# A change to a kernel

A Trainium2 kernel in raw Bass. Each change is traced through the code before it is run; then its result is given, and at the end why.

## The inputs

From the reference program:

~~~python
D_MODEL = 1024
BATCH = 1
SEQ = 2048
DEPTH = 1
DEC_BATCH = 8
DEC_SEQ = 1
PAST_LEN = 4096
PAGE_SIZE = 128
GLA_HEADS = 4
GLA_DV = D_MODEL // 2 // GLA_HEADS
GLA_DK = GLA_DV // 2
GLA_WIDTH = GLA_HEADS * GLA_DV
GLA_KWIDTH = GLA_HEADS * GLA_DK
GLA_RANK = 16
GLA_TAU = 16.0
GLA_CHUNK = 64
SWA_HEADS = 8
SWA_HD = 64
SWA_KV_HEADS = 2
SWA_GROUP = SWA_HEADS // SWA_KV_HEADS
SWA_WIDTH = SWA_HEADS * SWA_HD
SWA_KVWIDTH = SWA_KV_HEADS * SWA_HD
WINDOW = 128
MIX_WIDTH = GLA_WIDTH + SWA_WIDTH
EPS = 1e-6
NEG_INF = -1e30
SPLITS = (GLA_KWIDTH, GLA_KWIDTH, GLA_WIDTH, GLA_WIDTH, GLA_RANK,
          SWA_WIDTH, SWA_KVWIDTH, SWA_KVWIDTH, SWA_WIDTH)
IN_WIDTH = sum(SPLITS)
SPLIT_POINTS = [int(o) for o in np.cumsum(SPLITS)[:-1]]
kernel_name = "hymba_gla_swa_sink_step"
_drawn_inputs = setup_inputs
def setup_inputs(seed: int = 0) -> dict:
    key = jax.random.key(seed)
    ks = jax.random.split(key, 16)
    w_buf = min(WINDOW, PAST_LEN)
    f32 = jnp.float32
    return {
        "x_prompt": jax.random.normal(ks[0], (BATCH, SEQ, D_MODEL), f32),
        "x_sample": jax.random.normal(ks[1], (DEC_BATCH, DEC_SEQ, D_MODEL), f32),
        "state_gla": 0.5 * jax.random.normal(ks[2], (DEPTH, DEC_BATCH, GLA_HEADS, GLA_DK, GLA_DV), f32),
        "cache_win_k": jax.random.normal(ks[3], (DEPTH, DEC_BATCH, w_buf, SWA_KV_HEADS, SWA_HD), f32),
        "cache_win_v": jax.random.normal(ks[4], (DEPTH, DEC_BATCH, w_buf, SWA_KV_HEADS, SWA_HD), f32),
        "norm_in": 1.0 + 0.01 * jax.random.normal(ks[5], (DEPTH, D_MODEL), f32),
        "w_in": jax.random.normal(ks[6], (DEPTH, D_MODEL, IN_WIDTH), f32) * D_MODEL ** -0.5,
        "w_gate_up": jax.random.normal(ks[7], (DEPTH, GLA_RANK, GLA_KWIDTH), f32) * GLA_RANK ** -0.5,
        "b_gate": 0.1 * jax.random.normal(ks[8], (DEPTH, GLA_KWIDTH), f32),
        "gla_norm": 1.0 + 0.01 * jax.random.normal(ks[9], (DEPTH, GLA_DV), f32),
        "attn_sinks": 0.5 * jax.random.normal(ks[10], (DEPTH, SWA_HEADS), f32),
        "w_out": jax.random.normal(ks[11], (DEPTH, MIX_WIDTH, D_MODEL), f32) * MIX_WIDTH ** -0.5,
        "norm_f": 1.0 + 0.01 * jax.random.normal(ks[12], (D_MODEL,), f32),
    }
def setup_inputs(seed=0):
    import zlib
    import numpy as np
    out = dict(_drawn_inputs(seed))
    spreads = {}
    factors = {'norm_in': 3.645, 'gla_norm': 40.334, 'attn_sinks': 64.0, 'norm_f': 33.31}
    for name, (base, spread) in spreads.items():
        noise = np.random.default_rng([zlib.crc32(name.encode()), seed]).standard_normal(out[name].shape)
        drawn = base * np.exp(spread * noise) if base else spread * noise
        out[name] = __import__('jax').numpy.asarray(drawn.astype(out[name].dtype))
    for name, factor in factors.items():
        out[name] = (out[name] * factor).astype(out[name].dtype)
    return out
~~~

## The kernel

This version passes the check below. Parts that the changes do not touch are left out, as marked.

~~~python
from contextlib import ExitStack
import concourse.bass as bass
from concourse import mybir
F32 = mybir.dt.float32
F16 = mybir.dt.float16
BF16 = mybir.dt.bfloat16
I32 = mybir.dt.int32
ALU = mybir.AluOpType
ACT = mybir.ActivationFunctionType
AX = mybir.AxisListType
P = 128
D = 1024
DT = D // P
SEQ = 2048
NT = SEQ // P
NS = 8
EPS = 1e-6
TAU = 16.0
HG, DK, DV = 4, 64, 128
FT = HG * DK // P
KVH, GRP, HD = 2, 4, 64
RANK = 16
STACK = 64 + RANK
GROUPS = [("gqk", 512), ("sq", 512), ("sklow", 272), ("gv", 512), ("gg", 512), ("sg", 512)]
COL = {}
_c = 0
for _name, _n in GROUPS:
    COL[_name] = _c
    _c += _n
IN_W = _c
OUT_GROUPS = 2
NG = len(GROUPS) + OUT_GROUPS
# ... lines 33 to 48 left out
class Tile:
    def __init__(self, off, j=None):
        self.off, self.j = off, j
# ... lines 52 to 58 left out
    def static(self):
        return self.j is None
    @property
    def tokens(self):
# ... lines 63 to 66 left out
class Events:
    def __init__(self, sem, names):
        self.sem, self.names = sem, names
    def at(self, name, t):
        return t.n * len(self.names) + (self.names.index(name) + 1)
    def wait(self, eng, name, t):
        if not (t.static and t.off < 0):
            eng.wait_ge(self.sem, self.at(name, t))
class Ring:
    def __init__(self, banks, full, freed, order, tail=None, head=None, last=None):
        self.banks, self.full, self.freed, self.order = banks, full, freed, order
# ... lines 78 to 88 left out
    def bank(self, name, t):
        if self._in_head(t):
            return self.banks[self.head.index((name, t.off)) % 2]
        return self.banks[(len(self.order) * t.p + self._index(name, t)) % 2]
    def wait_full(self, eng, name, t):
        if self._in_head(t):
            eng.wait_ge(self.full, self.head.index((name, t.off)) + 1)
        else:
            eng.wait_ge(self.full, t.n * len(self.order) + (self._index(name, t) + 1))
    def wait_freed(self, eng, name, t):
        who = dict(self._list(t))[name]
        if self._in_head(t):
            before = self.head[:self.head.index((name, t.off)) + 1]
            eng.wait_ge(self.freed[who], sum(1 for u, _ in before if dict(self.order)[u] == who))
            return
        total = sum(1 for _, w in self.order if w == who)
        rank = [u for u, w in self._list(t) if w == who].index(name) + 1
        eng.wait_ge(self.freed[who], t.n * total + rank)
# ... lines 107 to 118 left out
def bcast(ap, axis, n):
    ap = ap.unsqueeze(axis)
    shape = list(ap.shape)
    shape[axis] = n
    return ap.broadcast_to(shape)
def hymba_step_kernel(nc, xT_d, xq_d, xsT_d, xs_d, w_d, gin_d, gout_d, wgu_d, bg_d, sink_d, normf_d, normfT_d,
                      state_d, kcT_d, vc_d, sinks_s_d, ident_d, tri_d, lvl_d, leafscan_d, band_d, older_d, window_d,
                      y_d, ys_d, Sp_d, kp_d, vp_d, Ss_d, ksT_d, vs_d):
    with ExitStack() as ctx:
        def sb(name, shape, dt=F32):
            return ctx.enter_context(nc.sbuf_tensor(name, shape, dt))
        def sem(name):
            return ctx.enter_context(nc.semaphore(name))
# ... lines 132 to 138 left out
        u_lo = sb("u_lo", [P, 2, DT, P], F16)
# ... lines 140 to 142 left out
        gv = sb("gla_v", [P, 2, HG * DV])
        q16 = sb("win_q_hi_lo", [P, 2, 2, GRP, P], F16)
# ... lines 145 to 164 left out
        gates = part(D)
        PT = part(2 * 2 * 2 * P).bitcast(F16).rearrange("p (s m l h c) -> p s m l h c", s=2, m=2, l=2, h=2)
        assert at[0] == 4096
        EX = part(8 * FT * P).rearrange("p (s f c) -> p s f c", s=8, f=FT)
# ... lines 169 to 181 left out
        ident = sb("ident", [P, P])
# ... lines 183 to 205 left out
        inv = sb("inv_scale", [P, NG])
# ... lines 207 to 215 left out
        banks = [ctx.enter_context(nc.psum_tensor(f"bank{i}", [P, 512], F32)) for i in range(8)]
        accS, accG = banks[6], banks[7]
# ... lines 218 to 237 left out
        init = sem("init_done")
        scored = sem("score_scale")
# ... lines 240 to 247 stand in the diff
                   ("sq", 1), ("gv", 1), ("gg", 0), ("sg", 0), ("gg", 1), ("sg", 1)])
        at_ring = Ring(banks[2:4], sem("attn_full"), {"act": sem("attn_freed_act"), "dve": sem("attn_freed_dve")},
                       [("s0", "dve"), ("s1", "dve"), ("s2", "dve"), ("s3", "dve"),
                        ("leaf0", "dve"), ("leaf1", "dve"), ("L1", "dve"), ("L2", "dve"),
                        ("y0", "dve"), ("y1", "dve")])
        tr = Ring(banks[4:6], sem("turn_full"), {"act": sem("turn_freed_act"), "dve": sem("turn_freed_dve")},
# ... lines 254 to 260 stand in the diff
        z_summed = sem("gate_weight_squares_summed")
        z_dve = sem("gate_scale_steps")
# ... lines 263 to 266 left out
        act_u = Events(sem("act_norm"), ["ssq", "ln", "exp", "hi"])
        dve_u = Events(sem("dve_norm"), ["ms", "n0", "n1", "rstd", "diag", "lo"])
        act_g = Events(sem("act_gla"), ["az", "ez", "l1", "leaf", "E"])
        dve_g = Events(sem("dve_gla"), ["mz", "la", "lc", "scan", "D", "leaf", "Q", "QF", "L16"])
        pool_g = Events(sem("pool_gla"), ["leaf", "D"])
        pool_w = Events(sem("pool_win"), ["gs"])
        win_kept = Events(sem("window_kept"), ["win"])
        dve_w = Events(sem("dve_win"), ["m0", "m1", "m2", "m3", "esi", "den", "rden"])
        act_w = Events(sem("act_win"), ["p0", "p1", "p2", "p3", "es"])
        act_q = Events(sem("act_query_hi"), ["qh"])
        dve_k = Events(sem("dve_key_hi"), ["kh", "gh"])
        act_p = Events(sem("act_probs_hi"), ["h0", "h1", "h2", "h3"])
        dve_p = Events(sem("dve_probs"), ["k0", "k1", "k2", "k3"])
        dve_v = Events(sem("dve_values"), ["vd", "vh", "vl"])
        v_last = sem("last_v")
        pe_pv = Events(sem("pe_pv"), ["pv0", "pv1", "pv2", "pv3"])
        pe_o = Events(sem("pe_gla_out"), ["o"])
        dve_o = Events(sem("dve_out"), ["sg", "amw", "oms", "on0", "on1", "orstd", "gg", "am", "amc", "rsc", "gsc0",
                                        "gsc1", "isc", "hms", "hn0", "hn1", "hr", "y"])
        act_o = Events(sem("act_out"), ["oss", "oln", "oexp", "hi0", "hi1", "hss", "hln", "hexp"])
        kT_in = sem("sample_keys_in")
# ... lines 288 to 299 stand in the diff
            return w_region[:, w_at[0] - n:w_at[0]]
# ... lines 301 to 303 left out
        s_kt = s_early[0:NS, 0:HG * DK]
        s_z = s_early[:, 256:352].rearrange("p (s f b) -> p s f b", s=6, f=FT)
# ... lines 306 to 312 stand in the diff
        s_pT = wpart(NS * 8).rearrange("p (b h) -> p b h", b=NS)
        s_gates = wpart(DT * NS).rearrange("p (d b) -> p d b", d=DT)
        s_og = wpart(DT * NS).rearrange("p (d b) -> p d b", d=DT)
        s_ogh = wpart(DT * NS // 2).bitcast(F16).rearrange("p (d b) -> p d b", d=DT)
        s_ogl = wpart(DT * NS // 2).bitcast(F16).rearrange("p (d b) -> p d b", d=DT)
        s_x = wpart(DT * NS).rearrange("p (d b) -> p d b", d=DT)
# ... lines 319 to 326 left out
        s_vnew = s_vnew_t[:, :]
        def after(eng, step):
            who, name = step.split("_")
            smp[who].wait(eng, name, Tile(0))
# ... lines 331 to 362 left out
        def _(sp):
# ... lines 364 to 406 left out
            sp.wait_ge(w_lo_done, NG)
            sp.wait_ge(w_hi_done, 2 * NG)
            def body(t):
# ... lines 410 to 413 left out
                if not (t.static and t.off + 2 > NT):
                    load_xT(t + 2)
                    load_xq(t + 2)
                if t.n == NT - 2:
                    act_u.wait(sp, "ssq", t + 2)
# ... lines 419 to 436 stand in the diff
            sp.dma_start(vp_d, vdiff[:, :]).then_inc(tail_out, 16)
            sp.wait_ge(v_in, 32)
            sp.dma_start(vs_d, s_v).then_inc(tail_out, 16)
            tr.wait_freed(sp, "SU", t)
            for h in range(HG):
                r, f = DK * (h % 2), h // 2
                sp.dma_start(Sp_d[h], S_bd[r:r + DK, f, h % 2, :]).then_inc(tail_out, 16)
            sp.wait_ge(kT_in, 16)
            after(sp, "dve_kT")
            sp.dma_start(ksT_d, s_kT).then_inc(tail_out, 16)
            pj.wait_freed(sp, "kv3", s)
            sp.dma_start(Ss_d[:, 0:NS // 2], s_states_at[0]).then_inc(tail_out, 16)
            sp.dma_start(Ss_d[:, NS // 2:NS], s_states_at[1]).then_inc(tail_out, 16)
            dve_o.wait(sp, "y", t)
# ... lines 451 to 453 left out
            sp.wait_ge(y_out, 16 * NT)
            sp.wait_ge(tail_out, 16 * (HG + KVH + 1 + 4 + 1))
        @block.tensor
        def _(pe):
# ... lines 458 to 464 left out
            def bc(t):
# ... lines 466 to 468 left out
                nc.tensor.matmul(pj.bank("bc", t)[:, 0:n], ones[0:n, :].broadcast_to([n, P]), diag[0:n, 0:n],
                                 start=True, stop=True).then_inc(pj.full, 1)
            def features(t, bank, at_, c0, ntile, step=P):
                n = t.tokens
                for f in range(ntile):
                    c = c0 + f * P
                    mm = split_product(bank[:, at_ + f * step:at_ + f * step + n],
                                       [(w_hi[:, d, c:c + P], w_lo[:, d, c:c + P],
                                         u_hi[:, t.p, d, 0:n], u_lo[:, t.p, d, 0:n]) for d in range(DT)])
                return mm
            def rows(t, bank, at_, c0, width, d0=0, d1=DT):
                n = t.tokens
                return split_product(bank[0:n, at_:at_ + width],
                                     [(u_hi[:, t.p, d, 0:n], u_lo[:, t.p, d, 0:n],
                                       w_hi[:, d, c0:c0 + width], w_lo[:, d, c0:c0 + width]) for d in range(d0, d1)],
                                     start=d0 == 0, stop=d1 == DT)
            def proj_rest(t, name, d0, d1=DT):
                mm = rows(t, pj.bank(name, t), 0, COL[name], 512, d0, d1)
                if d1 == DT:
                    mm.then_inc(pj.full, 1)
# ... lines 489 to 515 left out
            def proj(t, name, d1=DT, between={}):
# ... lines 517 to 522 left out
                if name in ("gqk", "sq"):
                    for f in range(4):
# ... lines 525 to 532 stand in the diff
                else:
                    mm = rows(t, bank, 0, COL[name], 512, 0, d1)
                if d1 == DT:
                    mm.then_inc(pj.full, 1)
            def scores(t, pair):
# ... lines 538 to 540 left out
                if pair == 0:
                    pj.wait_freed(pe, "sq", t)
                    pj.wait_freed(pe, "sklow", t)
# ... lines 544 to 604 left out
            def leaf_scores(t):
                for h in range(2):
                    at_ring.wait_free(pe, f"leaf{h}", t)
                dve_g.wait(pe, "leaf", t)
                for f in range(FT):
                    for h in range(2):
                        r = h * DK
                        mm = nc.tensor.matmul(at_ring.bank(f"leaf{h}", t)[:, f * P:f * P + P],
                                              EX[r:r + DK, S_LEAFK, f, :], QL[r:r + DK, f, :], start=True, stop=True)
                        if f == FT - 1:
                            mm.then_inc(at_ring.full, 1)
            def level_scores(t, name, l0):
# ... lines 617 to 624 left out
                mm.then_inc(at_ring.full, 1)
            def turn_keys(t):
                tr.wait_free(pe, "KST", t)
                dve_g.wait(pe, "QF", t)
                for f in range(FT):
                    tp = nc.tensor.transpose(tr.bank("KST", t)[:, f * P:f * P + P], EX[:, S_STATE, f, :], ident[:, :])
                tp.then_inc(tr.full, 1)
            def gla_out(t):
                if not (t.static and t.off == 0):
                    dve_o.wait(pe, "gg", t + -1)
# ... lines 635 to 640 stand in the diff
                                     skip_group_check=True)
                for h in range(HG):
                    mm = nc.tensor.matmul(accG[:, h * DV:h * DV + DV], AT[:, h, :],
                                          gv[:, t.p, h * DV:h * DV + DV], start=False, stop=h == HG - 1,
                                          skip_group_check=True)
                mm.then_inc(pe_o.sem, 1)
            def state_update(t):
                tr.wait_free(pe, "SU", t)
                tr.wait_freed(pe, "KST", t)
                bank = tr.bank("SU", t)
                for h in range(HG):
                    r, f = DK * (h % 2), h // 2
                    mm = nc.tensor.matmul(bank[r:r + DK, f * DV:f * DV + DV], KST[:, h * DK:h * DK + DK],
                                          gv[:, t.p, h * DV:h * DV + DV], start=True, stop=True)
                mm.then_inc(tr.full, 1)
            def turn_out(t, g):
                n = t.tokens
                name = f"og{g}"
                tr.wait_free(pe, name, t)
                dve_o.wait(pe, f"gsc{g}", t)
                bank = tr.bank(name, t)
                for k in range(4):
                    c = (4 * g + k) * P
                    tp = nc.tensor.transpose(bank[:, k * P:k * P + n], gates[0:n, c:c + P], ident[0:n, 0:n])
                tp.then_inc(tr.full, 1)
            def out_proj(t, g, d0=0, d1=DT):
# ... lines 667 to 681 left out
            def s_begin(name):
                pj.wait_free(pe, name, S)
                return pj.bank(name, S)
# ... lines 685 to 688 left out
            def s_gate_up():
                bank = s_begin("z")
                pj.wait_freed(pe, "low", S)
                for f in range(FT):
                    mm = nc.tensor.matmul(bank[:, f * NS:f * NS + NS], wgu[0:RANK, f * P:f * P + P], glT[:, :],
                                          start=True, stop=True)
                mm.then_inc(pj.full, 1)
            def s_turn_keys():
                bank = s_begin("kt")
                pj.wait_freed(pe, "gqk", S)
                for f in range(FT):
                    tp = nc.tensor.transpose(bank[0:NS, f * P:f * P + P], gk[:, S.p, f, 0:NS], ident[:, :])
                tp.then_inc(pj.full, 1)
            def s_scores():
                bank = s_begin("sc")
                pj.wait_freed(pe, "sq", S)
                after(pe, "dve_kT")
                for b in range(NS):
                    mm = nc.tensor.matmul(bank[0:NS * 8, 0:P], s_qs[:, NS * 8 * b:NS * 8 * (b + 1)], s_kT[:, b, :],
                                          start=b == 0, stop=b == NS - 1)
# ... lines 709 to 720 stand in the diff
                bank = s_begin("pT")
                after(pe, "dve_pn")
                nc.tensor.transpose(bank[:, 0:NS * 8], s_p, ident[0:NS * 8, 0:NS * 8]).then_inc(pj.full, 1)
            def s_values():
                bank = s_begin("pv")
                pj.wait_freed(pe, "pT", S)
                pe.wait_ge(v_in, 32)
# ... lines 728 to 743 stand in the diff
                nc.tensor.matmul(bank[:, 0:src.shape[1]], ones[:, :].broadcast_to([P, P]), src, start=True, stop=True
                                 ).then_inc(pj.full, 1)
            def s_out_proj():
                bank = s_begin("y")
# ... lines 748 to 753 left out
                mm.then_inc(pj.full, 1)
# ... lines 755 to 784 left out
            def body(t):
                nxt = t + 1
                early = t.static and t.off == 0
                if not early:
                    proj(nxt, "gqk")
                    scores(t, 0)
                    proj(nxt, "sq")
                turn_probs(t, 0)
                turn_probs(t, 1)
# ... lines 794 to 812 stand in the diff
                values(t, 3)
# ... lines 814 to 829 left out
                out_proj(t, 1)
            iterations(pe, body)
            t = Tile(NT - 1)
            proj(S, "gqk")
# ... lines 834 to 873 stand in the diff
        def _(act):
            def square_rows(t):
                n, s = t.tokens, xst[0:t.tokens, t.p]
                act.wait_ge(xq_in, (t.n + 1) * 16)
                nc.scalar.activation(xq[0:n, :], xq[0:n, :], ACT.Square, accum_out=s[:, 0:1]).then_inc(act_u.sem, 1)
            def norm_rows(t):
# ... lines 880 to 883 left out
                nc.scalar.activation(s[:, 3:4], s[:, 2:3], ACT.Exp, scale=-0.5).then_inc(act_u.sem, 1)
            def split_u(t):
                n = t.tokens
                pj.wait_freed(act, "bc", t)
# ... lines 888 to 890 left out
            def take_qk(t):
# ... lines 892 to 895 left out
                nc.scalar.activation(gk[:, t.p, :, 0:n], bank[:, 2:4, 0:n], ACT.Identity,
                                     scale=inv[:, 0:1]).then_inc(pj.freed["act"], 1)
            def take_sq(t):
                n = t.tokens
                pj.wait_full(act, "sq", t)
# ... lines 901 to 909 left out
                else:
                    nc.scalar.activation(q16[:, t.p, 0], bank, ACT.Identity, scale=V_UNIT).then_inc(act_q.sem, 1)
            def take_gate(t, g):
                n, name = t.tokens, ("gg", "sg")[g]
                pj.wait_full(act, name, t)
                if g == 0 and not (t.static and t.off == 0):
                    tr.wait_full(act, "og1", t + -1)
# ... lines 917 to 925 stand in the diff
                nc.scalar.copy(glT16[:, :], tr.bank("glT", t).bitcast(F16)[0:STACK, 0:P]).then_inc(tr.freed["act"], 1)
# ... lines 927 to 929 left out
            def log_gate(t):
# ... lines 931 to 936 left out
                nc.scalar.activation(EX[:, 1], EX[:, 1], ACT.Exp, scale=-1.0).then_inc(act_g.sem, 1)
# ... lines 938 to 967 left out
            def take_kst(t):
                tr.wait_full(act, "KST", t)
                nc.scalar.copy(KST[:, :], tr.bank("KST", t)[:, 0:2 * P]).then_inc(tr.freed["act"], 1)
# ... lines 971 to 991 left out
            def final_root(t):
                n = t.tokens
                dve_o.wait(act, "hms", t)
                nc.scalar.activation(hst[0:n, 2:3], hst[0:n, 1:2], ACT.Ln).then_inc(act_o.sem, 1)
                act_o.wait(act, "hln", t)
                nc.scalar.activation(hst[0:n, 3:4], hst[0:n, 2:3], ACT.Exp, scale=-0.5).then_inc(act_o.sem, 1)
            def hi_w(i):
# ... lines 999 to 1002 left out
                for half in (slice(0, 4), slice(4, DT)):
                    nc.scalar.activation(hi[:, half], src[:, half], ACT.Identity, scale=half_scale(i, half.start // 4)
                                         ).then_inc(w_hi_done, 1)
# ... lines 1006 to 1011 stand in the diff
            def s_take_kv():
                pj.wait_full(act, "sklow", S)
                bank = pj.bank("sklow", S)
                nc.scalar.activation(glow[:, :], bank[0:NS, 2 * P:2 * P + RANK], ACT.Identity, scale=inv[0:NS, 2:3])
# ... lines 1016 to 1018 left out
            def s_low():
                pj.wait_full(act, "low", S)
                nc.scalar.copy(glT[:, :], pj.bank("low", S)[0:RANK, 0:NS]).then_inc(pj.freed["act"], 1)
            def s_take_gates():
                pj.wait_full(act, "gates", S)
                bank = pj.bank("gates", S)[:, 0:DT * NS].rearrange("p (d b) -> p d b", d=DT)
                nc.scalar.activation(s_gates[:, 0:4], bank[:, 0:4], ACT.Silu, scale=inv[:, 4:5])
                nc.scalar.activation(s_gates[:, 4:8], bank[:, 4:8], ACT.Silu, scale=inv[:, 5:6]
                                     ).then_inc(pj.freed["act"], 1)
                nc.scalar.preload_act_table_set(LOG_EXP_SET)
# ... lines 1029 to 1038 left out
            def s_probs():
                after(act, "dve_nm")
                s_step(s_st[:, 3:4], s_sink[:, 0:1], ACT.Exp, bias=s_st[:, 1:2])
                nc.scalar.activation(s_p, pj.bank("sc", S)[0:NS * 8, 0:P], ACT.Exp, bias=s_st[:, 1:2],
                                     accum_out=s_st[:, 4:5]).then_inc(pj.freed["act"], 1)
# ... lines 1044 to 1071 left out
            def body(t):
                nxt = t + 1
                early = t.static and t.off == 0
# ... lines 1075 to 1123 left out
            probs(t, 1)
            s_take_kv()
# ... lines 1126 to 1147 stand in the diff
            s_rsqrt(s_hn[:, 1, :], s_hn[:, 2, :], s_hn[:, 3, :], "hs", ["hln"])
        @block.vector
        def _(dve):
# ... lines 1151 to 1184 left out
            def take_kv(t):
# ... lines 1186 to 1193 left out
                low = bank[:, 2 * P:2 * P + RANK]
# ... lines 1195 to 1214 left out
                V.scalar_tensor_tensor(out=q16[:, t.p, 1], in0=pj.bank("sq", t)[:, :].rearrange(
                    "p (f c) -> p f c", f=GRP), scalar=V_UNIT, in1=q16[:, t.p, 0], op0=ALU.mult, op1=ALU.subtract
                                       ).then_inc(pj.freed["dve"], 1)
# ... lines 1218 to 1234 left out
            def sums(t):
# ... lines 1236 to 1241 left out
                for f in range(FT):
                    V.tensor_tensor_scan(bsum[:, f, :], leafscan[:, 0, :], EX[:, 2, f, :], 0.0, ALU.mult, ALU.add)
                    sc = V.tensor_tensor_scan(lsum[:, f, :], leafscan[:, 1, :], EX[:, 3, f, :], 0.0, ALU.mult, ALU.add)
# ... lines 1245 to 1264 left out
            def assemble_leaves(t):
                for h in range(2):
                    at_ring.wait_full(dve, f"leaf{h}", t)
                    V.tensor_tensor(heads_of(h), at_ring.bank(f"leaf{h}", t)[:, 0:FT * P].rearrange(
                        "p (f c) -> p f c", f=FT), bcast(leafmask[:, :], 1, FT), ALU.mult
                                    ).then_inc(at_ring.freed["dve"], 1)
# ... lines 1271 to 1295 left out
            def update_state(t):
                tr.wait_full(dve, "SU", t)
                bank = tr.bank("SU", t)
                for h in range(HG):
                    r, f = DK * (h % 2), h // 2
                    s = S_bd[r:r + DK, f, h % 2, :]
                    up = V.scalar_tensor_tensor(out=s, in0=s, scalar=dec[r:r + DK, f:f + 1],
                                                in1=bank[r:r + DK, f * DV:f * DV + DV], op0=ALU.mult, op1=ALU.add)
                up.then_inc(tr.freed["dve"], 1)
# ... lines 1305 to 1322 left out
            def take_pt(t, u):
# ... lines 1324 to 1327 left out
                tr.wait_freed(dve, f"pt{u}", t)
# ... lines 1329 to 1337 stand in the diff
                V.reciprocal(wst[:, 5, :], wst[:, 4, :]).then_inc(dve_w.sem, 1)
            def gate_window(t):
                n = t.tokens
                pool_w.wait(dve, "gs", t)
                pe_pv.wait(dve, "pv3", t)
                V.scalar_tensor_tensor(out=gates[0:n, 512:1024], in0=accS[0:n, :], scalar=vsc[0:n, :],
                                       in1=gates[0:n, 512:1024], op0=ALU.mult, op1=ALU.mult).then_inc(dve_o.sem, 1)
                dve_o.wait(dve, "sg", t)
                V.tensor_reduce(amax[0:n, 0:1], gates[0:n, 512:1024], AX.X, ALU.max, apply_absolute_value=True
                                ).then_inc(dve_o.sem, 1)
            def mean_heads(t):
                o = ost[0:t.tokens]
                act_o.wait(dve, "oss", t)
                V.tensor_scalar(o[:, 1, :], o[:, 0, :], 1.0 / DV, EPS, ALU.mult, ALU.add).then_inc(dve_o.sem, 1)
            def gate_gla(t):
# ... lines 1353 to 1357 left out
                for h in range(HG):
                    g = gates[0:n, h * DV:h * DV + DV]
                    gg = V.scalar_tensor_tensor(out=g, in0=accG[0:n, h * DV:h * DV + DV], scalar=o[:, 5, h:h + 1],
# ... lines 1361 to 1398 left out
            def final_scale(t):
                n = t.tokens
                h = hst[0:n]
                act_o.wait(dve, "hexp", t)
                rsqrt_step(dve_o, ["hn0", "hn1", "hr"], h[:, 1:2], h[:, 3:4], h[:, 4:5], h[:, 5:6], t)
                V.scalar_tensor_tensor(out=xres[0:n, :], in0=xres[0:n, :], scalar=h[:, 5:6], in1=normf[0:n, :],
                                       op0=ALU.mult, op1=ALU.mult).then_inc(dve_o.sem, 1)
# ... lines 1406 to 1409 left out
            def power_steps(total, col, done, n0):
                half_exp, unscale, scale = (col[:, k:k + 1].bitcast(I32) for k in (1, 2, 3))
# ... lines 1412 to 1421 left out
            def square_sum(i):
                if i >= 1:
                    dve.wait_ge(w_row, i)
                    dve.wait_ge(w_bound, i)
                dve.wait_ge(w_gram, i + 1)
                V.tensor_tensor_reduce(lsum[:, 0, :], gram_at(i), ident[:, :], 1.0, 0.0, ALU.mult, ALU.add,
                                       wcol[:, 0:1]).then_inc(w_row, 1)
# ... lines 1429 to 1468 left out
            def s_window():
                dve.wait_ge(kT_in, 16)
                pj.wait_freed(dve, "sklow", S)
                s_done(V.tensor_copy(s_kT[:, :, P - 1:P], s_knew[:, :].unsqueeze(2)))
# ... lines 1473 to 1475 left out
                s_done(V.tensor_reduce(s_st[:, 0:1], pj.bank("sc", S)[0:NS * 8, 0:P], AX.X, ALU.max, negate=True))
# ... lines 1477 to 1485 left out
            def s_states(r):
                after(dve, "pool_sa")
                pj.wait_full(dve, f"kv{r}", S)
                s = s_states_at[r // 2][:, 2 * (r % 2):2 * (r % 2) + 2].rearrange("p b f c -> p (b f c)")
                s_freed(V.tensor_tensor(s, s, pj.bank(f"kv{r}", S)[:, :], ALU.add))
# ... lines 1491 to 1597 left out
            for i in range(3, NG):
                if i == NG - 1:
                    dve.wait_ge(w_lo_done, i)
# ... lines 1601 to 1609 stand in the diff
                if i == 4:
                    power_steps(accG[:, NG + 1:NG + 2], zcol, z_dve, 0)
                    V.tensor_scalar(zcol[:, 4:5], zcol[:, 3:4], W_TOP, None, ALU.mult).then_inc(z_dve, 1)
                    V.tensor_scalar(zcol[:, 5:6], inv[:, 2:3], zcol[:, 2:3], 1.0 / W_TOP / V_UNIT, ALU.mult, ALU.mult
# ... lines 1614 to 1629 left out
            def body(t):
                nxt = t + 1
                early = t.static and t.off == 0
# ... lines 1633 to 1638 left out
                take_pt(t, 0)
# ... lines 1640 to 1646 stand in the diff
                    factors(t)
                take_pt(t, 2)
                if not early:
# ... lines 1650 to 1655 stand in the diff
                if not (t.static and t.off + 2 > NT):
                    mean_square(t + 2)
                gate_window(t)
                mean_heads(t)
# ... lines 1660 to 1684 left out
            take_pt(t, 0)
# ... lines 1686 to 1713 stand in the diff
            residual(t, [0])
# ... lines 1715 to 1725 left out
        def _(pool):
            G = nc.gpsimd
# ... lines 1728 to 1736 left out
            def gates_over_sums(t):
# ... lines 1738 to 1740 left out
                G.tensor_tensor(g, g, bcast(wst[:, 5, :], 2, HD), ALU.mult).then_inc(pool_w.sem, 1)
            def split_gate_weight():
# ... lines 1743 to 1749 left out
                G.tensor_scalar(w, w, zcol[64:STACK, 4:5], None, ALU.mult).then_inc(z_split, 1)
                pool.wait_ge(z_split, 2)
                G.tensor_tensor(wgu16[64:STACK, :], w, wgu16[64:STACK, :], ALU.subtract).then_inc(z_split, 1)
            split_gate_weight()
            pool.wait_ge(w_lo_done, NG)
            G.memset(QE, 0.0).then_inc(init, 1)
# ... lines 1756 to 1758 left out
                differences(t + 1)
# ... lines 1760 to 1765 stand in the diff
            for h, ready in enumerate(("q2z", "q2a")):
# ... lines 1767 to 1773 stand in the diff
            pool.wait_ge(state_in, 32)
            for i, s in enumerate(s_states_at):
                a = s_z[:, 4, :, NS // 2 * i:NS // 2 * (i + 1)].rearrange("p f b -> p b f")
                s_step(G.tensor_tensor(s, s, bcast(a, 3, DV), ALU.mult))
# ... lines 1778 to 1786 stand in the diff
def _columns():
    import numpy as np
    heads = np.concatenate([np.arange(HD) + HD * (GRP * kv + f) for f in range(GRP) for kv in range(KVH)])
    gq, gk, gv, gg, low, sq, sk, sv, sg = np.split(
        np.arange(IN_W), np.cumsum([256, 256, 512, 512, 16, 512, 128, 128]))
    return [np.concatenate([gq, gk]), sq[heads], np.concatenate([sk, sv, low]), gv, gg, sg[heads]], heads
def kernel(**inputs):
# ... lines 1794 to 1802 left out
    rows = lambda w: w.reshape(DT, P, -1).transpose(1, 0, 2).reshape(P, -1)
# ... lines 1804 to 1865 left out
~~~

## The check

Each version is built for the chip and then run in the instruction-level simulator with its race detector on. The run must end, and the outputs must be finite and agree with the reference within bounds. A version can fail by a data race, a semaphore race, a deadlock, NaN or inf, wrong values, a read of memory that it has not written, or a refusal by the build. The simulator fills memory that was never written with NaN and refuses most reads of bytes that still belong to an earlier tile.

## Change 1, to the kernel above

~~~diff
--- before.py
+++ after.py
@@ -240,8 +240,8 @@
         pj = Ring(banks[0:2], sem("proj_full"), {"act": sem("proj_freed_act"), "dve": sem("proj_freed_dve")},
                   [("bc", "dve"), ("gqk", "act"), ("sq", "dve"), ("sklow", "dve"), ("gv", "act"),
                    ("gg", "act"), ("sg", "act")],
-                  [("bc", "dve"), ("gqk", "act"), ("kt", "act"), ("sklow", "act"), ("gv", "act"), ("low", "act"),
-                   ("z", "dve"), ("gates", "act"), ("sq", "act"), ("kv0", "dve"), ("kv1", "dve"), ("sc", "act"),
+                  [("bc", "dve"), ("gqk", "act"), ("kt", "act"), ("sklow", "act"), ("low", "act"), ("z", "dve"),
+                   ("gates", "act"), ("sq", "act"), ("kv0", "dve"), ("kv1", "dve"), ("sc", "act"),
                    ("kv2", "dve"), ("kv3", "dve"), ("pT", "dve"), ("o", "dve"), ("pv", "dve"), ("ss", "dve"),
                    ("y", "dve"), ("hs", "dve")],
                   [("bc", 0), ("sklow", 0), ("bc", 1), ("gqk", 0), ("sq", 0), ("sklow", 1), ("gv", 0), ("gqk", 1),
@@ -254,7 +254,7 @@
                   [("pt0", "dve"), ("pt1", "dve"), ("pt2", "dve"), ("pt3", "dve"), ("KST", "act"),
                    ("glT", "act"), ("z", "dve"), ("SU", "dve"), ("og0", "dve"), ("og1", "dve")],
                   last=[("pt0", "dve"), ("pt1", "dve"), ("pt2", "dve"), ("pt3", "dve"), ("KST", "act"),
-                        ("SU", "dve"), ("og0", "dve"), ("og1", "dve")])
+                        ("og0", "dve"), ("og1", "dve"), ("SU", "dve")])
         low_turned = sem("first_low_turned")
         ident_half = sem("ident_half_made")
         cleared = sem("stacks_cleared")
@@ -288,12 +288,14 @@
         v_in = sem("sample_values_in")
         state_in = sem("sample_state_in")
         s_sink_in = sem("sample_sinks_in")
+        s_gv_full = sem("sample_values_summed")
+        s_gv_taken = sem("sample_values_taken")
         sx_in = sem("sample_x_in")
         smp = {"act": Events(sem("sample_act"), ["az", "ez", "l1", "a", "es", "oln", "oexp", "hln", "hexp"]),
                "dve": Events(sem("sample_dve"), [
                    "ns", "mz", "la", "kT", "mx", "nm", "den", "rden", "pn", "sq", "n0", "n1", "rstd", "on", "gg", "am", "amc", "rsc", "rscs", "og", "hi", "lo",
                    "isc", "h0", "h1", "hsq", "hsum", "hn0", "hn1", "hr", "hn", "out"]),
-               "pool": Events(sem("sample_pool"), ["q2z", "q2a", "q2", "sa0", "sa", "qsz", "km", "am"])}
+               "pool": Events(sem("sample_pool"), ["q2z", "q2a", "q2", "km0", "km1", "sa0", "sa", "qsz", "km2", "km3", "am"])}
         w_at = [0]
         def wpart(n):
             w_at[0] += n
@@ -306,7 +308,10 @@
         s_q2 = s_early[:, 352:384].rearrange("p (f b h) -> p f b h", f=FT, b=NS)
         s_kT = wpart(NS * P).rearrange("p (b c) -> p b c", b=NS)
         s_v = wpart(NS * P).rearrange("p (b c) -> p b c", b=NS)
-        s_km = wpart(NS * HG * DK).rearrange("p (b c) -> p b c", b=NS)[0:NS]
+        s_km = [m.rearrange("p (b c) -> p b c", b=2)[0:NS] for m in (
+            u_lo[:, 1].rearrange("p d c -> p (d c)").bitcast(F32),
+            q16[:, 0].rearrange("p l f c -> p (l f c)").bitcast(F32),
+            wpart(2 * HG * DK), wpart(2 * HG * DK))]
         s_qs = wpart(NS * (NS * 8 + 8))
         s_p = wpart(P)[0:NS * 8]
         s_st = wpart(8)[0:NS * 8]
@@ -419,18 +424,18 @@
                     sp.dma_start(s_states_at[0], state_d[:, 0:NS // 2]).then_inc(state_in, 16)
                     dve_u.wait(sp, "lo", t + 2)
                     sp.dma_start(s_states_at[1], state_d[:, NS // 2:NS]).then_inc(state_in, 16)
+                    pj.wait_full(sp, "sq", t + 2)
+                    sp.dma_start(s_kT, kcT_d).then_inc(kT_in, 16)
+                    sp.dma_start(s_v[0:P - 1], vc_d).then_inc(v_in, 16)
+                    pj.wait_freed(sp, "sklow", t + 2)
+                    sp.dma_start(s_v[P - 1:P], s_vnew).then_inc(v_in, 16)
+                    sp.dma_start(s_x, xsT_d).then_inc(sx_in, 16)
                 dve_o.wait(sp, "y", t)
                 sp.dma_start(y_d[bass.ds(t.n, 1)].rearrange("a p c -> (a p) c"), xres).then_inc(y_out, 16)
             iterations(sp, body)
             t, s = Tile(NT - 1), Tile(NT)
             sp.wait_ge(y_out, t.n * 16)
             sp.dma_start(xres, xq_d[bass.ds(t.n, 1)].rearrange("a p c -> (a p) c")).then_inc(xres_in, 16)
-            pj.wait_full(sp, "sq", s)
-            sp.dma_start(s_kT, kcT_d).then_inc(kT_in, 16)
-            sp.dma_start(s_v[0:P - 1], vc_d).then_inc(v_in, 16)
-            pj.wait_freed(sp, "sklow", s)
-            sp.dma_start(s_v[P - 1:P], s_vnew).then_inc(v_in, 16)
-            sp.dma_start(s_x, xsT_d).then_inc(sx_in, 16)
             sp.wait_ge(v_last, 1)
             for kv in range(KVH):
                 sp.dma_start(kp_d[kv], k_last[HD * kv:HD * kv + HD, :]).then_inc(tail_out, 16)
@@ -525,8 +530,6 @@
                         mm = features(t, bank, f * P, COL[name] + f * P, 1)
                         for step, i in between.get(f, ()):
                             step(i)
-                elif name == "gates":
-                    mm = features(t, bank, 0, COL["gg"], DT, step=NS)
                 elif name == "sklow":
                     features(t, bank, 0, COL[name], 1)
                     mm = rows(t, bank, P, COL[name] + P, P + RANK)
@@ -635,6 +638,8 @@
                     tr.wait_freed(pe, "SU", t + -1)
                 at_ring.wait_freed(pe, "L2", t)
                 pj.wait_freed(pe, "gv", t)
+                if t.static and t.off == NT - 1:
+                    pe.wait_ge(s_gv_taken, 1)
                 for f in range(FT):
                     nc.tensor.matmul(accG[:, f * 2 * DV:(f + 1) * 2 * DV], EX[:, S_INTER, f, :],
                                      S_bd[:, f].rearrange("p h c -> p (h c)"), start=f == 0, stop=False,
@@ -709,12 +714,12 @@
                 mm.then_inc(pj.full, 1)
             def s_outer(r):
                 bank = s_begin(f"kv{r}")
-                after(pe, "pool_km")
-                pj.wait_freed(pe, "gv", S)
+                after(pe, f"pool_km{r}")
+                pe.wait_ge(s_gv_taken, 1)
                 for b in range(2):
                     for h in range(HG):
                         c, o = (2 * b + h // 2) * DV, DK * (h % 2)
-                        mm = nc.tensor.matmul(bank[o:o + DK, c:c + DV], s_km[:, 2 * r + b, h * DK:h * DK + DK],
+                        mm = nc.tensor.matmul(bank[o:o + DK, c:c + DV], s_km[r][:, b, h * DK:h * DK + DK],
                                               gv[0:NS, S.p, h * DV:h * DV + DV], start=True, stop=True)
                 mm.then_inc(pj.full, 1)
             def s_turn_probs():
@@ -728,16 +733,30 @@
                 for b in range(NS):
                     mm = nc.tensor.matmul(bank[:, 8 * b:8 * b + 8], s_v[:, b, :], s_pT[:, b, :], start=True, stop=True)
                 mm.then_inc(pj.full, 1)
-            def s_gla_out():
-                bank = s_begin("o")
-                pj.wait_freed(pe, "kv3", S)
-                after(pe, "pool_q2")
-                for b in range(NS):
+            def s_gates(f0, f1):
+                bank = s_begin("gates") if f0 == 0 else pj.bank("gates", S)
+                mm = features(S, bank, f0 * NS, COL["gg"] + f0 * P, f1 - f0, step=NS)
+                if f1 == DT:
+                    mm.then_inc(pj.full, 1)
+            def s_gv(d0, d1):
+                if d0 == 0:
+                    dve_o.wait(pe, "gg", S + -2)
+                mm = rows(S, accG, 0, COL["gv"], 512, d0, d1)
+                if d1 == DT:
+                    mm.then_inc(s_gv_full, 1)
+            def s_gla_out(b0, b1):
+                bank = pj.bank("o", S)
+                if b0 == 0:
+                    s_begin("o")
+                    pj.wait_freed(pe, "kv3", S)
+                    after(pe, "pool_q2")
+                for b in range(b0, b1):
                     for f in range(FT):
                         c = b * HG + f * 2
                         mm = nc.tensor.matmul(bank[:, c:c + 2], s_state(b)[:, f, :], s_q2[:, f, b, :],
                                               start=True, stop=True)
-                mm.then_inc(pj.full, 1)
+                if b1 == NS:
+                    mm.then_inc(pj.full, 1)
             def s_sum(name, step, src):
                 bank = s_begin(name)
                 after(pe, step)
@@ -794,19 +813,20 @@
                 scores(t, 1)
                 if early:
                     proj(nxt, "gv")
+                    proj(t, "gg")
                 else:
                     proj(nxt, "sklow")
                     proj(nxt, "gv", 4)
                 values(t, 0)
                 values(t, 1)
+                if early:
+                    leaf_scores(t)
                 turn_probs(t, 2)
                 turn_probs(t, 3)
                 if early:
-                    proj(t, "gg")
-                leaf_scores(t)
-                if early:
                     proj(t, "sg")
                 else:
+                    leaf_scores(t)
                     proj_rest(nxt, "gv", 4)
                 values(t, 2)
                 level_scores(t, "L1", 0)
@@ -834,40 +854,50 @@
             scores(t, 0)
             s_turn_keys()
             proj(S, "sklow")
-            proj(S, "gv", 4)
+            s_gv(0, 2)
             turn_probs(t, 0)
             turn_probs(t, 1)
             scores(t, 1)
-            proj_rest(S, "gv", 4)
             s_turn_low()
+            s_gv(2, 4)
+            s_gate_up()
+            s_gates(0, 2)
+            s_gv(4, 5)
             values(t, 0)
             values(t, 1)
-            s_gate_up()
-            proj(S, "gates")
+            s_gates(2, 4)
+            s_gv(5, 6)
             leaf_scores(t)
+            s_gates(4, 6)
+            s_gv(6, 7)
             turn_probs(t, 2)
             turn_probs(t, 3)
-            proj(S, "sq")
+            s_gates(6, 8)
+            s_gv(7, 8)
             level_scores(t, "L1", 0)
             level_scores(t, "L2", 2)
             values(t, 2)
             values(t, 3)
             turn_keys(t)
+            proj(S, "sq")
             gla_out(t)
-            state_update(t)
             s_outer(0)
             s_outer(1)
             s_scores()
+            turn_out(t, 0)
+            turn_out(t, 1)
             s_outer(2)
             s_outer(3)
-            turn_out(t, 0)
-            turn_out(t, 1)
-            out_proj(t, 0)
+            state_update(t)
+            out_proj(t, 0, 0, 4)
             s_turn_probs()
-            s_gla_out()
+            for k in range(4):
+                out_proj(t, 0, 4 + k, 5 + k)
+                s_gla_out(2 * k, 2 * k + 2)
             s_values()
+            out_proj(t, 1, 0, 2)
             s_sum("ss", "dve_sq", s_on[:, 0, :])
-            out_proj(t, 1)
+            out_proj(t, 1, 2)
             s_out_proj()
             s_sum("hs", "dve_hsum", s_hn[:, 0, :])
         @block.scalar
@@ -917,9 +947,8 @@
                 nc.scalar.activation(gates[0:n, g * 512:g * 512 + 512], pj.bank(name, t)[0:n, :], ACT.Silu,
                                      scale=inv[0:n, 4 + g:5 + g]).then_inc(pj.freed["act"], 1)
             def take_gv(t):
-                n = t.tokens
                 pj.wait_full(act, "gv", t)
-                nc.scalar.activation(gv[0:n, t.p, :], pj.bank("gv", t)[0:n, :], ACT.Identity, scale=inv[0:n, 3:4]
+                nc.scalar.activation(gv[:, t.p, :], pj.bank("gv", t)[:, :], ACT.Identity, scale=inv[:, 3:4]
                                      ).then_inc(pj.freed["act"], 1)
             def take_low(t):
                 tr.wait_full(act, "glT", t)
@@ -1006,6 +1035,10 @@
             S = Tile(NT)
             def s_step(out, x, fn, **kw):
                 nc.scalar.activation(out, x, fn, **kw).then_inc(smp["act"].sem, 1)
+            def s_take_gv():
+                act.wait_ge(s_gv_full, 1)
+                nc.scalar.activation(gv[0:NS, S.p, :], accG[0:NS, :], ACT.Identity, scale=inv[0:NS, 3:4]
+                                     ).then_inc(s_gv_taken, 1)
             def s_take_kt():
                 pj.wait_full(act, "kt", S)
                 nc.scalar.copy(s_kt, pj.bank("kt", S)[0:NS, 0:HG * DK]).then_inc(pj.freed["act"], 1)
@@ -1126,22 +1159,22 @@
             final_root(t + -1)
             probs_hi(t, 0)
             probs_hi(t, 1)
-            take_gv(S)
             s_low()
             probs(t, 2)
             probs(t, 3)
             sink_term(t)
             s_log_gate()
             s_decay()
-            s_take_gates()
             probs_hi(t, 2)
             probs_hi(t, 3)
+            s_take_gv()
+            s_take_gates()
+            take_kst(t)
             take_sq(S)
-            take_kst(t)
             head_norm(t)
-            s_probs()
             take_out(t, 0)
             take_out(t, 1)
+            s_probs()
             s_rsqrt(s_on[:, 1, :], s_on[:, 2, :], s_on[:, 3, :], "ss", ["oln"])
             final_square(t)
             final_root(t)
@@ -1329,9 +1362,10 @@
                 V.tensor_tensor(PT[:, u % 2, 1].rearrange("p l h c -> p (l h) c"),
                                 PT[:, u % 2, 0].rearrange("p l h c -> p (l h) c"), bcast(older16[:, :], 1, 4),
                                 ALU.mult).then_inc(dve_p.sem, 1)
-            def denominators(t):
+            def sink_steps(t):
                 at_ring.wait_freed(dve, "s3", t)
                 V.tensor_tensor(wst[:, 2, :], wst[:, 0, :], sink[:, :], ALU.add).then_inc(dve_w.sem, 1)
+            def denominators(t):
                 act_w.wait(dve, "es", t)
                 V.tensor_tensor(wst[:, 4, :], wst[:, 1, :], wst[:, 2, :], ALU.add).then_inc(dve_w.sem, 1)
                 dve_w.wait(dve, "den", t)
@@ -1601,9 +1635,12 @@
                     row_max(Tile(0), 0)
                     row_max(Tile(0), 1)
                     first_take_z()
+                if i == NG - 2:
+                    square_sum(i + 1)
                 lo_w(i, 0)
                 if i < NG - 1:
-                    square_sum(i + 1)
+                    if i < NG - 2:
+                        square_sum(i + 1)
                     if i == 4:
                         take_kv(Tile(1))
                     scale_w(i + 1)
@@ -1640,7 +1677,9 @@
                 take_pt(t, 1)
                 row_max(t, 2)
                 row_max(t, 3)
-                if not early:
+                if early:
+                    sink_steps(t)
+                else:
                     final_scale(t + -1)
                 if early:
                     dve.wait_ge(init, 2)
@@ -1650,6 +1689,8 @@
                     take_kv(nxt)
                 take_pt(t, 3)
                 assemble_leaves(t)
+                if not early:
+                    sink_steps(t)
                 denominators(t)
                 assemble_levels(t)
                 take_z(t)
@@ -1686,28 +1727,29 @@
             take_pt(t, 1)
             row_max(t, 2)
             row_max(t, 3)
+            sink_steps(t)
             s_take_z()
-            final_scale(t + -1)
+            assemble_leaves(t)
             denominators(t)
             s_log_decay()
-            assemble_leaves(t)
             take_pt(t, 2)
             take_pt(t, 3)
             assemble_levels(t)
-            s_window()
+            final_scale(t + -1)
             gate_window(t)
             mean_heads(t)
-            update_state(t)
+            s_window()
             s_states(0)
-            s_states(1)
             gate_gla(t)
             scale_rows(t)
+            s_states(1)
             s_row_max()
-            s_states(2)
-            s_states(3)
             take_out(t, 0)
             take_out(t, 1)
             s_normalise()
+            s_states(2)
+            s_states(3)
+            update_state(t)
             V.tensor_scalar(vdiff[:, :], vf[:, t.p, :], inv[:, 2:3], 1.0 / V_UNIT, ALU.mult, ALU.mult
                             ).then_inc(v_last, 1)
             s_take_probs()
@@ -1760,6 +1802,9 @@
             iterations(pool, body)
             def s_step(ins):
                 ins.then_inc(smp["pool"].sem, 1)
+            def mask_keys(r):
+                s_step(G.tensor_tensor(s_km[r], bcast(s_kt, 1, 2), bcast(ident[0:NS, 2 * r:2 * r + 2], 2, HG * DK),
+                                       ALU.mult))
             S = Tile(NT)
             pj.wait_freed(pool, "gqk", S)
             s_step(G.memset(s_q2, 0.0))
@@ -1767,7 +1812,11 @@
                 r = h * DK
                 after(pool, f"pool_{ready}")
                 s_step(G.tensor_copy(s_q2[r:r + DK, :, :, h], gq[r:r + DK, S.p, :, 0:NS]))
-            after(pool, "pool_q2")
+            pj.wait_freed(pool, "kt", S)
+            for r in range(2):
+                after(pool, ("pool_q2", "pool_km0")[r])
+                mask_keys(r)
+            after(pool, "pool_km1")
             gates_over_sums(Tile(NT - 1))
             pool_w.wait(pool, "gs", Tile(NT - 1))
             after(pool, "act_a")
@@ -1778,9 +1827,9 @@
             after(pool, "pool_sa")
             pj.wait_full(pool, "sq", S)
             s_step(G.memset(s_qs, 0.0))
-            after(pool, "pool_qsz")
-            pj.wait_freed(pool, "kt", S)
-            s_step(G.tensor_tensor(s_km, bcast(s_kt, 1, NS), bcast(ident[0:NS, 0:NS], 2, HG * DK), ALU.mult))
+            for r in range(2, 4):
+                after(pool, ("pool_qsz", "pool_km2")[r - 2])
+                mask_keys(r)
             after(pool, "dve_am")
             G.partition_all_reduce(s_am[:, 1, :], s_am[:, 0, :], P, bass.bass_isa.ReduceOp.max
                                    ).then_inc(smp["pool"].sem, 1)
~~~

### Trace

1. Hunks in order.
 - `pj` sample list: "gv" leaves it, banks 0 and 1.
 - `tr` last list: "SU" goes behind og0 and og1, banks 4 and 5.
 - Semaphores `s_gv_full` and `s_gv_taken` are new; the pool events gain km0 to km3.
 - `s_km` becomes four pieces: `u_lo[:, 1]`, `q16[:, 0]` and two `wpart(512)`.
 - SP: the sample loads move into trip NT-2, before the y store.
 - PE: `gates` branch dropped, `gla_out` waits `s_gv_taken`, `s_outer` indexes `s_km[r]`, new `s_gates`, `s_gv`, split `s_gla_out`, first trip and tail reordered.
 - ACT: `take_gv` covers all rows, `s_take_gv` is new, tail reordered.
 - DVE: `sink_steps` split off, `square_sum(7)` earlier, tail reordered.
 - Pool: `mask_keys(r)`, two early and two late.

2. Sample list of `pj`: S = Tile(16), p = 0, so the bank is index mod 2. bc 0, gqk 1, kt 0, sklow 1, low 0, z 1, gates 0, sq 1, kv0 0, kv1 1, sc 0, kv2 1, kv3 0, pT 1, o 0, pv 1, ss 0, y 1, hs 0. PE issues gqk, kt, sklow, low, z, gates, sq, kv0, kv1, sc, kv2, kv3, pT, o, pv, ss, y, hs, so full counts match. ACT frees gqk, kt, sklow, low, gates, sq, sc; DVE frees bc, z, kv0, kv1, kv2, kv3, then the rest. Both follow the list. Tile 15's sg sits at 7+6 = 13, bank 1, so bc on bank 0 keeps the alternation.

3. `tr` for tile 15: base 10. KST 14 bank slot 0, og0 15 slot 1, og1 16 slot 0, SU 17 slot 1. PE issues turn_keys, turn_out 0, turn_out 1, state_update. DVE runs take_out 0, take_out 1, update_state. SU reuses og0's bank and `tr.wait_free(pe, "SU", t)` guards it. ACT also takes og0, but pt0 of a following tile reuses an og bank under the same kind of dve release in steady state; the body of DVE take_out is left out.

4. Sizes of `s_km`: `u_lo[:, 1]` is 8·128 = 1024 F16 = 512 F32 = 2·256. `q16[:, 0]` is 2·4·128 = 1024 F16, also 512. In `mask_keys` the operands are [8,2,256] from `bcast(s_kt, 1, 2)` and `ident[0:NS, 2r:2r+2]`. All are SBUF on Pool, which is legal.

5. Does km0 overwrite live `u_lo[:, 1]`, tile 15's low part? Tile 15's projections are issued in trip 14 (head shows gg1 and sg1 before the steady rings). Pool waits `pj.wait_freed(pool, "kt", S)`, and kt is a PE transpose issued after all of them. The Trainium skill (TensorE) says matmuls complete in program order, so the chain PE, ACT copy, Pool orders the overwrite. `q16[:, 0]` was read by scores(14), also before kt, and the S branch of take_sq is separate from `else: nc.scalar.activation(q16[:, t.p, 0]`; its target is left out, but `s_scores` reads `s_qs`. scores(15) uses half 1.

6. km2 and km3 lie in the weight region. They follow `pj.wait_full(pool, "sq", S)` and qsz. sq is still the last S projection; gv and gates precede it on PE. SP's s_kT, s_v and s_x loads wait for the same full count.

7. `s_gates` is written by ACT before sq has run. Shrinking `s_km` moves it: 1024 + 1024 + 1024 + 576 + 128 + 8 + 64 = 3848, up to 3912 in F32 words. If rows are IN_W = 2832 F16 = 1416 words, row 2 starts at 2832; the offset 1016 to 1080 is F16 columns 2032 to 2160. gg spans 1808 to 2320, and those columns are spent once gates is full. sq columns are 512 to 1024, so they are untouched. The region's declaration is left out; the old offset 4872 fell in row 3 at columns 1248 to 1376, likewise outside sq.

8. accG: `s_gv(0, 2)` waits `dve_o.wait(pe, "gg", S + -2)`, that is tile 14, whose gate_gla is accG's last reader. Pieces 0-2, 2-4, 4-5, 5-6, 6-7, 7-8 cover d = 0..7, start only at d0 = 0, and nothing else writes bank 7 between them. `s_gv_full` becomes 1, ACT writes `gv[0:NS, 0]`, `s_gv_taken` becomes 1, and gla_out(15) waits for it. The old gv half 0 was read by state_update(14), earlier on PE. `s_outer` waits `s_gv_taken`. The start=True of gla_out then clears the bank's written bits, so no stale sum follows; the waits above keep a collision away.

9. `s_gates`: 0-2, 2-4, 4-6, 6-8 land at columns 0,16,32,48; `COL["gg"] + f0 * P` runs through sg, which is adjacent. Only f1 = 8 increments. `s_gla_out` increments once at b1 = 8, with disjoint columns and start=True, stop=True each.

10. Tail deadlock, first half. DVE sink_steps needs only s3. s_take_z needs z, hence ACT s_low; ACT reaches it after probs_hi(1). assemble_leaves needs leaf_scores, issued after values 0 and 1, which need take_pt 0 and 1, already passed. ACT then sink_term (esi ready), s_log_gate, s_decay after DVE s_log_decay, then probs_hi 2 and 3, which need turn_probs 2 and 3 and let take_pt 2 and 3 go. s_take_gv needs s_gv(7,8), behind turn_probs. No cycle.

11. Second half. take_kst needs turn_keys; take_sq(S) needs sq and Pool's qsz; Pool needs denominators and the decay, both passed. head_norm needs gla_out, then mean_heads. s_window needs kT_in, which SP issues once sq is full. DVE states 0, gate_gla, scale_rows, states 1 free kv0 (for sc) and kv1 (for kv2). s_row_max precedes take_out. ACT s_probs after take_out frees sc for kv3. PE turn_out sits after s_scores and before kv2, so ACT can move. state_update needs og0 freed, before DVE's s_states(2). It closes.

12. SP in trip 14 holds back y(14) until sq(S). The only later need is xres for tile 15, used in residual(15) past these steps. final_scale(14) is placed directly before gate_window(15), so the `dve_o` order hr, y, sg stays; nothing of tile 15 on `dve_o` precedes it.

13. `dve_w`: row_max 2 and 3 come before sink_steps in all three paths, so m3, esi, den, rden stay in order. den(t-1) reads `wst[:, 2]` before the new write. Sample events: ns, mz, la, kT, mx order kept; pool order q2, km0, km1, sa0, sa, qsz, km2, km3, am matches the names.

14. First trip: PE now has gv1, gg0, values, leaf_scores, turn_probs 2 and 3, sg0; head lists gv1, gg0, sg0. Could leaf_scores wait on a DVE stuck in take_pt(0,2)? The line `factors(t)` stands before `take_pt(t, 2)`, so the leaf event comes first. ACT's order there is left out.

15. `square_sum(7)` before `lo_w(6, 0)`: it waits w_row 7, w_bound 7, w_gram 8, and its own increments keep order. Whether PE's gram 7 or its staging needs lo_w(6, 0) is in lines left out; the printed lines show no such edge. `take_gv` over 128 rows only serves full tiles, as S no longer calls it.

16. No printed line leads to a fault. The riskiest new access is the Pool write of km0 and km1 over `u_lo[:, 1]` and `q16[:, 0]`, closed by `pj.wait_freed(pool, "kt", S)`. Next comes accG, closed by the "gg" wait and `s_gv_taken`. What remains is the unseen set-up around `square_sum` and ACT's first trip. The forecast is a pass.

Verdict before the run: it passes the check (chance of passing: 77 in 100).

### Result

The version passed the check. It also gave the right result on a Trainium2 chip.

## Why change 1 passed

A near version deadlocked:

~~~text
DeadlockException: Deadlock detected!
simulate(): machine quiescent with 24 timeline(s) still parked — deadlock:
  core 0 I-11356: parked on SemWait { wait: SyncWait { sync_type: semaphore, id: 160, ant_name: Some("dve_out"), wait_mode: sem_ge_imm, wait_value: Some(273), wait_reg: None }, receive_overhead_ns: 8 }
  core 0 I-14765: parked on SemWait { wait: SyncWait { sync_type: semaphore, id: 160, ant_name: Some("dve_out"), wait_mode: sem_ge_imm, wait_value: Some(271), wait_reg: None }, receive_overhead_ns: 7 }
[cut]
~~~

From that version to this one:

~~~diff
--- before.py
+++ after.py
@@ -425,4 +425,10 @@
                     dve_u.wait(sp, "lo", t + 2)
                     sp.dma_start(s_states_at[1], state_d[:, NS // 2:NS]).then_inc(state_in, 16)
+                    pj.wait_full(sp, "sq", t + 2)
+                    sp.dma_start(s_kT, kcT_d).then_inc(kT_in, 16)
+                    sp.dma_start(s_v[0:P - 1], vc_d).then_inc(v_in, 16)
+                    pj.wait_freed(sp, "sklow", t + 2)
+                    sp.dma_start(s_v[P - 1:P], s_vnew).then_inc(v_in, 16)
+                    sp.dma_start(s_x, xsT_d).then_inc(sx_in, 16)
                 dve_o.wait(sp, "y", t)
                 sp.dma_start(y_d[bass.ds(t.n, 1)].rearrange("a p c -> (a p) c"), xres).then_inc(y_out, 16)
@@ -431,10 +437,4 @@
             sp.wait_ge(y_out, t.n * 16)
             sp.dma_start(xres, xq_d[bass.ds(t.n, 1)].rearrange("a p c -> (a p) c")).then_inc(xres_in, 16)
-            pj.wait_full(sp, "sq", s)
-            sp.dma_start(s_kT, kcT_d).then_inc(kT_in, 16)
-            sp.dma_start(s_v[0:P - 1], vc_d).then_inc(v_in, 16)
-            pj.wait_freed(sp, "sklow", s)
-            sp.dma_start(s_v[P - 1:P], s_vnew).then_inc(v_in, 16)
-            sp.dma_start(s_x, xsT_d).then_inc(sx_in, 16)
             sp.wait_ge(v_last, 1)
             for kv in range(KVH):
@@ -1736,6 +1736,6 @@
             take_pt(t, 3)
             assemble_levels(t)
+            final_scale(t + -1)
             gate_window(t)
-            final_scale(t + -1)
             mean_heads(t)
             s_window()
~~~

The risky place is DVE's tail, because `dve_o` is a cumulative count. `at` gives `t.n * 18` plus the position in the list of 18 names. `sg` is name 1, so `dve_o.wait(dve, "sg", t)` for tile 15 waits for 15·18 + 1 = 271. That value is reached only if all 18 events of tile 14 are already counted, and the last four, `hn0`, `hn1`, `hr` and `y`, come from `final_scale(t + -1)`.

The near version ran `gate_window(t)` first. The count stood at 14·18 + 14 = 266 (`hms` of tile 14), and the `sg` instruction raised it to 267. DVE then waited for 271, while the four missing increments stood behind that wait in its own program.

The message shows a wait for 271 on `dve_out`, which matches. The wait for 273 is `oms` of tile 15, likely ACT's `head_norm`, whose lines are left out; `mean_heads` never ran to raise it.

This version places `final_scale(t + -1)` directly before `gate_window(t)`, so 270 is reached before `sg` makes 271. The rule comes from the code, in `Events.at` and the `dve_o` list, and the message confirms it. The simulator and the chip both ran this version correctly. The near version was not run on a chip; by the code its wait could not be met there either.

The trace in hindsight. Step 12 decided it: it noted that `final_scale(14)` stands directly before `gate_window(15)`, so "the `dve_o` order hr, y, sg stays". It did not compute the wait value 271, but the reason is the real one. Step 16 ranked other places as riskier, the Pool write over `u_lo[:, 1]` and `q16[:, 0]`, and accG.



Steps 3, 14 and 15 leaned on left-out lines: DVE's `take_out`, ACT's first trip, and the set-up around `square_sum(7)`. Step 7 assumed the layout of the weight region. The pass settles for the simulator that none of these faults the run, and the chip's right result agrees.

To carry over. When one engine's steps are reordered under a cumulative event counter, compute each wait's number and check that every increment of the earlier tile, above all those the same engine issues, stands before the first wait on the next tile's events.
